# A change to a kernel

A Trainium2 kernel in Tile. Each change is traced through the code before it is run; then its result is given, and at the end why.

## The inputs

From the reference program:

~~~python
D_MODEL = 1024
BATCH = 1
SEQ = 256
DEPTH = 2
GRID_W = 64
CTX_LEN = 256
N_EVEN = (DEPTH + 1) // 2
N_ODD = DEPTH // 2
EPS = 1e-6
A_CH = D_MODEL // 2
CONV_K = 31
B_CH = D_MODEL // 2
B_HEADS = 8
B_HD = B_CH // B_HEADS
CHUNK = 128
IN_E = 2 * A_CH + 2 * B_CH
QK_NOPE = 128
QK_ROPE = 64
V_HD = 128
MLA_HEADS = D_MODEL // V_HD
Q_RANK = 384
KV_RANK = 256
IN_O = Q_RANK + KV_RANK + QK_ROPE
ROPE_AXIS = QK_ROPE // 2
ROPE_FREQS = ROPE_AXIS // 2
ROPE_BASE = 10000.0
Q_BLOCK = 128
ATTN_SCALE = (QK_NOPE + QK_ROPE) ** -0.5
D_FF = 2816
N_EXPERTS = 8
TOP_K = 2
D_EXPERT = 3584
DEPTH_2 = 1
HEAD_DIM = 64
ATTN_SCALE_2 = HEAD_DIM ** -0.5
SWA_HEADS = 8
SWA_KV_HEADS = 2
SWA_WINDOW = 128
SWA_Q = SWA_HEADS * HEAD_DIM
SWA_KV = SWA_KV_HEADS * HEAD_DIM
SSM_WIDTH = 512
SSM_GROUP = 16
SSM_GROUPS = SSM_WIDTH // SSM_GROUP
SSM_STATE = 64
DT_MIN = 0.001
DT_MAX = 0.1
MOBA_HEADS = 8
MOBA_KV_HEADS = 2
MOBA_BLOCK = 256
MOBA_TOPK = 3
MOBA_Q_CHUNK = 64
MOBA_Q = MOBA_HEADS * HEAD_DIM
def setup_inputs(seed=0):
    out = dict(first_inputs(seed))
    for name, value in second_inputs(seed + 1).items():
        if name != "x":
            out[name + "_2"] = value
    return out
def setup_inputs(seed=0):
    import zlib
    import numpy as np
    out = dict(_drawn_inputs(seed))
    spreads = {}
    factors = {'e_conv_b': 8.0,
     'e_ln_a_g': 7.093,
     'e_ln_a_b': 7.167,
     'e_ln_v_g': 8.0,
     'e_ln_v_b': 8.0,
     'e_b_s': 8.0,
     'o_g_q': 8.0,
     'o_g_kv': 8.0,
     'norm_mix_2': 5.911,
     'sinks_2': 77.425,
     'lam_re_2': 64.0,
     'lam_im_2': 37.52,
     'log_step_2': 39.384,
     'b_re_2': 52.28,
     'b_im_2': 53.024,
     'c_re_2': 52.872,
     'c_im_2': 51.68,
     'norm_ffn_2': 8.721,
     'norm_final_2': 22.541}
    for name, (base, spread) in spreads.items():
        noise = np.random.default_rng([zlib.crc32(name.encode()), seed]).standard_normal(out[name].shape)
        drawn = base * np.exp(spread * noise) if base else spread * noise
        out[name] = __import__('jax').numpy.asarray(drawn.astype(out[name].dtype))
    for name, factor in factors.items():
        out[name] = (out[name] * factor).astype(out[name].dtype)
    return out
~~~

## The kernel

This version passes the check below. Parts that the changes do not touch are left out, as marked.

~~~python
import math
from contextlib import ExitStack
from itertools import chain
import numpy as np
import concourse.bass as bass
import concourse.tile as tile
from concourse import mybir
from concourse.bass import ds
F32 = mybir.dt.float32
F32R = mybir.dt.float32r
I32 = mybir.dt.int32
AF = mybir.ActivationFunctionType
ALU = mybir.AluOpType
AX = mybir.AxisListType
ET = mybir.EngineType
# ... lines 16 to 21 left out
        self.at = {}
        self.parts = []
# ... lines 24 to 26 left out
        self.at[name] = (self.n, arr.shape[1])
# ... lines 28 to 38 left out
def pack(inp):
# ... lines 40 to 63 left out
    xs = np.stack([f["x"][0, :128], f["x"][0, 128:], f["ctx"][0, :128], f["ctx"][0, 128:]], axis=1)
# ... lines 65 to 79 left out
    out["eff13"] = np.stack([np.concatenate([blk(w1, slice(c * 128, c * 128 + 128)),
                                             blk(w3, slice(c * 128, c * 128 + 128))], axis=1) for c in range(22)])
    u = []
    for c0, c1 in FF_GROUPS:
        for d in range(2):
            for c in range(c0, c1, 2):
                u.append(blk(w2[c * 128:(c + 2) * 128], slice(d * 512, d * 512 + 512)))
# ... lines 87 to 91 left out
    for cs in (kv, np.arange(384)):
        for h in range(2):
            u.append(blk(w[h * 512:(h + 1) * 512], cs))
# ... lines 95 to 97 left out
    out["ouqn"] = np.stack([np.concatenate(nope[4 * i:4 * i + 4], axis=1) for i in range(2)])
    rp = []
    for c in range(4):
        for pm in (np.arange(64), perm):
            rp.append(blk(w, np.concatenate([2 * c * 192 + 128 + pm, (2 * c + 1) * 192 + 128 + pm])))
    out["ouqr"] = np.stack([np.concatenate(rp[4 * i:4 * i + 4], axis=1) for i in range(2)])
    w = f["o_w_ukv"][0]
    kc = [blk(w, slice(h * 256, h * 256 + 128)) for h in range(8)]
    vc = [blk(w, np.concatenate([np.arange(h * 256 + 128, h * 256 + 256) for h in range(4 * b, 4 * b + 4)]))
          for b in range(2)]
    out["oukv"] = np.stack([np.concatenate(vc, axis=1), np.concatenate(kc, axis=1)])
# ... lines 109 to 113 left out
    moe = np.empty((8, 42, 128, 2048), np.float32)
    for e in range(8):
        for b in range(7):
            cs = slice(b * 512, (b + 1) * 512)
            for z, w in enumerate((w1[e], w3[e])):
                for h in range(2):
                    moe[e, b * 4 + z * 2 + h] = blk(w[h * 512:(h + 1) * 512], cs)
        for u in range(14):
            moe[e, 28 + u] = blk(w2[e][u * 256:(u + 1) * 256])
    out["moe"] = moe
    r8 = np.arange(8, dtype=np.float32)
    tri = (r8[None, :] < r8[:, None]).astype(np.float32)
    out["cmoe"] = np.concatenate([
        np.broadcast_to(tri.reshape(1, 64), (128, 64)), np.broadcast_to(r8, (128, 8)),
# ... lines 128 to 134 stand in the diff
        z = np.zeros((2, 64, 16, 2, 16), np.float32)
        for g in range(2):
            z[g, :, :, g, :] = v[:, g].transpose(1, 0, 2)
        return z.reshape(128, 512)
    out["ssmp"] = np.stack([pad_states(f["b_re_2"][0]), pad_states(f["b_im_2"][0]),
                            pad_states(f["c_re_2"][0].transpose(0, 2, 1)),
                            pad_states(f["c_im_2"][0].transpose(0, 2, 1))], axis=1)
    w = f["w_in_2"][0]
    hd = lambda o, c: np.concatenate([np.arange(o + c * 64, o + c * 64 + 64),
                                      np.arange(o + (c + 4) * 64, o + (c + 4) * 64 + 64)])
    ch = [np.arange(768 + c * 128, 896 + c * 128) for c in range(4)]
    ch += [np.arange(512, 640)] + [hd(0, c) for c in range(4)]
    ch += [np.arange(1792, 1920)] + [hd(1280, c) for c in range(4)]
    out["w2in"] = np.stack([np.concatenate([blk(w, ch[2 * i]), blk(w, ch[2 * i + 1])], axis=1) for i in range(7)]
# ... lines 149 to 155 left out
    for d in range(4):
        u.append(np.concatenate([gch(0, 2 * d), gch(0, 2 * d + 1)], axis=1))
        u.append(np.concatenate([gch(2, 2 * d), gch(2, 2 * d + 1)], axis=1))
        u.append(np.concatenate(two(ws, d) + two(wm, d), axis=1))
    wg = f["w_glu_2"][0]
    for z in range(2):
        u.append(np.concatenate([blk(wg, slice(c * 128 + o, c * 128 + o + 128))
                                 for c in (2 * z, 2 * z + 1) for o in (0, 512)], axis=1))
    for d in range(4):
        u.append(np.concatenate([gch(1, 2 * d), gch(1, 2 * d + 1)], axis=1))
    for d in range(2):
        u.append(np.concatenate(two(wb, 2 * d) + two(wb, 2 * d + 1), axis=1))
    w = f["w_out_2"][0]
    for d in range(2):
        for h in range(2):
            u.append(blk(w[h * 512:(h + 1) * 512], slice(d * 512, d * 512 + 512)))
    out["w2mix"] = np.stack(u)
    w1, w2 = f["w_ff1_2"][0], f["w_ff2_2"][0]
    out["w2ff"] = np.stack([z for i in range(16) for z in (
        np.concatenate([blk(w1, slice(c * 128, c * 128 + 128)) for c in (2 * i, 2 * i + 1)], axis=1),
        blk(w2[i * 256:(i + 1) * 256]))])
    q = np.arange(128, dtype=np.float32)
    own = np.where(q[:, None] >= q[None, :], q[:, None] - q[None, :], np.float32(1e30))
    prev = q[:, None] - q[None, :] + 128
    win = np.where(prev < 128, prev, np.float32(1e30))
    out["dist"] = np.stack([np.concatenate([own, win, own], axis=1), np.concatenate([own, prev, own], axis=1)], axis=1)
    t = np.arange(256)
    pos = np.stack([t // 64, t % 64], axis=1).astype(np.float32)
    inv = (np.float32(10000.0) ** (-np.arange(16, dtype=np.float32) / np.float32(16))).astype(np.float32)
    ang = (pos[:, :, None, None] * inv) * np.ones((1, 1, 2, 1), np.float32)
    cs = np.cos(ang.astype(np.float32)).reshape(256, 64)
    sn = (np.sin(ang.astype(np.float32)) * np.array([-1.0, 1.0], np.float32)[None, None, :, None]).reshape(256, 64)
    out["ropen"] = np.stack([z.reshape(2, 128, 64).transpose(1, 0, 2) for z in (cs, sn)], axis=1)
    out["ropet"] = np.stack([np.concatenate([z.T, z.T], axis=0) for z in (cs, sn)], axis=1)
    return {k: np.ascontiguousarray(v, dtype=np.float32) for k, v in out.items()}
# ... lines 191 to 196 stand in the diff
class K:
    def __init__(self, nc, tc, a, es):
        self.nc, self.tc, self.a, self.es = nc, tc, a, es
        self.spare = None
        self.rings, self.turn = [], 0
    def pool(self, name, bufs=1, **kw):
        return self.es.enter_context(self.tc.tile_pool(name=name, bufs=bufs, **kw))
    def unit(self, src, n=2048):
        if self.spare is not None:
            raw = self.spare()
        else:
            pool, name = self.rings[self.turn % len(self.rings)]
            self.turn += 1
            raw = pool.tile([128, 2048], F32, name=name)
        self.nc.sync.dma_start(raw[:, :n], src)
        return raw
    def split(self, src, n):
        h = self.whl.tile([128, 1024], F32R, name="wh")
        l = self.whl.tile([128, 1024], F32R, name="wl")
        self.nc.scalar.copy(h[:, :n], src)
        self.nc.vector.tensor_sub(l[:, :n], src, h[:, :n].bitcast(F32))
        return h[:, :n], l[:, :n]
    def halves(self, src, n=1024):
        raw = self.unit(src, 2 * n)
        return [self.split(raw[:, h * n:(h + 1) * n], n) for h in range(2)]
    def mm3(self, ps, s, m, first, last):
        mm = self.nc.tensor.matmul
        mm(ps, s[0], m[0], start=first, stop=False)
        mm(ps, s[0], m[1], start=False, stop=False)
        mm(ps, s[1], m[0], start=False, stop=last)
    def rsqrt(self, v, n):
# ... lines 228 to 236 left out
        for _ in range(3):
# ... lines 238 to 255 left out
        for _ in range(3):
# ... lines 257 to 265 left out
    def four(self):
        return ([self.pO.tile([128, 512], F32, name="psO") for _ in range(2)]
                + [self.pA.tile([128, 512], F32, name="psA") for _ in range(2)])
# ... lines 269 to 273 left out
def run(gen, n=None):
    while n is None or n > 0:
        if next(gen, None) is None:
            return
        n = n and n - 1
def ada_part(k, l, i):
    nc, a = k.nc, k.a
    ps = k.pT.tile([128, 512], F32, name="psT")
    for kc in range(8):
        raw = k.unit(a["w_ada"][l, kc * 128:(kc + 1) * 128, i * 2048:(i + 1) * 2048])
# ... lines 284 to 288 left out
    for j in range(4):
        src = a["b_ada"][l, i * 2048 + j * 512:i * 2048 + (j + 1) * 512].unsqueeze(0)
# ... lines 291 to 293 left out
    pt = k.pT.tile([128, 512], F32, name="psT")
# ... lines 295 to 332 left out
        k.nc.vector.tensor_scalar(d, k.ident, rs, None, op0=ALU.mult)
        return d
def mod_T(k, sums, A, B, H, L, by_tile=True):
# ... lines 336 to 340 left out
    for g, d2 in order:
        sl = slice(g * 256, (g + 1) * 256)
        if g not in dg:
            dg[g] = [sums.diag(2 * g + t) for t in range(2)]
        ps = k.pA.tile([128, 512], F32, name="psA")
# ... lines 346 to 351 left out
        for z in range(2):
            d = 2 * d2 + z
            zs = slice(z * 256, (z + 1) * 256)
# ... lines 355 to 362 left out
def layer0_mixer(k):
# ... lines 364 to 374 left out
    w0 = k.halves(a["ein"][0])
# ... lines 376 to 390 left out
            ps = k.pA.tile([128, 512], F32, name="psA") if c else k.pO.tile([128, 512], F32, name="psO")
# ... lines 392 to 401 left out
    for b in (1, 0):
        pss = [k.pA.tile([128, 512], F32, name="psA") for _ in range(2)] + [
            (k.pA if b else k.pO).tile([128, 512], F32, name="psA" if b else "psO") for _ in range(2)]
        for h in range(2):
            raw = k.unit(a["ein"][4 + 2 * b + h])
            for q in range(2):
                w = k.split(raw[:, q * 1024:(q + 1) * 1024], 1024)
                for kk in range(2):
                    kc = h * 4 + q * 2 + kk
                    sl = slice(kk * 512, (kk + 1) * 512)
                    for t in range(4):
                        ts_ = slice(t * 128, (t + 1) * 128)
# ... lines 414 to 436 left out
    pcv = k.pA.tile([128, 512], F32, name="psA")
# ... lines 438 to 446 left out
        sl = slice(t, t + 256)
# ... lines 448 to 466 left out
    at = []
    for t in range(4):
        ps = (k.pO if t % 2 else k.pT).tile([128, 512], F32, name="psO" if t % 2 else "psT")
# ... lines 470 to 480 left out
        ps = k.pT.tile([128, 512], F32, name="psT")
# ... lines 482 to 484 left out
        nc.scalar.activation(s, ps, AF.Silu, scale=lg[:, c:c + 1], bias=lb[:, c:c + 1])
# ... lines 486 to 489 left out
        ps = k.pA.tile([128, 512], F32, name="psA")
# ... lines 491 to 495 left out
        ps = k.pA.tile([128, 512], F32, name="psA")
# ... lines 497 to 500 left out
    def out_part(d, h, pss, tmajor=False):
        raw = k.unit(a["ewout"][2 * d + h])
# ... lines 503 to 508 left out
        for q, kk, t in idx:
            kc = (1 - h) * 4 + q * 2 + kk
            sl = slice(kk * 512, (kk + 1) * 512)
            ts_ = slice(t * 128, (t + 1) * 128)
            k.mm3(pss[t], (catH[:, kc, ts_], catL[:, kc, ts_]), (ws[q][0][:, sl], ws[q][1][:, sl]),
                  h == 0 and q == 0 and kk == 0, h == 1 and q == 1 and kk == 1)
    pss0 = ([k.pO.tile([128, 512], F32, name="psO") for _ in range(2)]
            + [k.pA.tile([128, 512], F32, name="psA") for _ in range(2)])
# ... lines 517 to 520 left out
    pss1 = ([k.pA.tile([128, 512], F32, name="psA") for _ in range(2)]
            + [k.pO.tile([128, 512], F32, name="psO") for _ in range(2)])
# ... lines 523 to 532 left out
def residual(k, t, d, ps, g, sums=True):
    nc = k.nc
    m = k.tmp.tile([128, 512], F32, name="act", bufs=k.nact)
    sl = slice(d * 512, (d + 1) * 512)
# ... lines 537 to 540 left out
def layer0_ffn(k):
# ... lines 542 to 546 left out
    w0 = k.halves(a["eff13"][0])
# ... lines 548 to 555 left out
    for c0, c1 in FF_GROUPS:
        hid = {}
# ... lines 558 to 561 left out
                ps = k.pA.tile([128, 512], F32, name="psA")
# ... lines 563 to 570 left out
            hH = p.tile([128, 512], F32R, name="hidH")
            hL = p.tile([128, 512], F32R, name="hidL")
# ... lines 573 to 578 left out
        last = c1 == FF_GROUPS[-1][1]
        for d in range(2):
# ... lines 581 to 587 left out
            for c, cc, t in idx:
                if c not in ws:
                    raw = k.unit(a["eff2"][un + (c - c0) // 2], 1024)
# ... lines 591 to 595 left out
                ts_ = slice(t * 128, (t + 1) * 128)
# ... lines 597 to 604 left out
    k.nc.scalar.activation(H, ps, AF.Identity, scale=g)
    k.nc.vector.scalar_tensor_tensor(L, ps, g, H.bitcast(F32), op0=ALU.mult, op1=ALU.subtract)
def layer1_attention(k):
# ... lines 608 to 617 left out
    w0 = k.halves(a["owin"][0], 768)
# ... lines 619 to 622 left out
    def w_in(b, ntile, widths):
        pss = [k.pA.tile([128, 512], F32, name="psA") for _ in range(2)]
        if ntile == 4:
            pss += [k.pO.tile([128, 512], F32, name="psO") for _ in range(2)]
        for h in range(2):
            ws = k.halves(a["owin"][2 * b + h], 768) if b + h else w0
            run(ada, 1)
            for q, w in enumerate(ws):
                for kk in range(2):
                    kc = h * 4 + q * 2 + kk
                    for t in range(ntile):
                        sl = slice(kk * 384, kk * 384 + widths[t])
                        ts_ = slice(t * 128, (t + 1) * 128)
# ... lines 636 to 638 left out
    def latent(pss, width, g, name):
# ... lines 640 to 650 left out
        H = p.tile([128, nch, n * 128], F32R, name=name + "H", tag=tag, bufs=2)
        L = p.tile([128, nch, n * 128], F32R, name=name + "L", tag=tag, bufs=2)
        for c in range(nch):
            ps = k.pA.tile([128, 512], F32, name="psA")
# ... lines 655 to 672 left out
    raw = k.unit(a["oukv"][0])
    v = k.big.tile([128, 4, 1024], F32, name="xTH")
    for b in range(2):
        w = k.split(raw[:, b * 1024:(b + 1) * 1024], 1024)
        for t in range(4):
            ps = k.pA.tile([128, 512], F32, name="psA")
            for kc in range(2):
                sl = slice(kc * 512, (kc + 1) * 512)
                ts_ = slice(t * 128, (t + 1) * 128)
                k.mm3(ps, (kvT[0][:, kc, ts_], kvT[1][:, kc, ts_]), (w[0][:, sl], w[1][:, sl]), kc == 0, kc == 1)
            nc.scalar.copy(v[:, t, b * 512:(b + 1) * 512], ps)
    ps = k.pA.tile([128, 512], F32, name="psA")
# ... lines 685 to 688 left out
    raw = k.unit(a["oukv"][1])
# ... lines 690 to 693 left out
            ps = k.pA.tile([128, 512], F32, name="psA")
# ... lines 695 to 700 left out
    for u in range(2):
        raw = k.unit(a["ouqn"][u], 1536)
# ... lines 703 to 705 left out
                ps = k.pA.tile([128, 512], F32, name="psA")
# ... lines 707 to 711 left out
    for u in range(2):
        raw = k.unit(a["ouqr"][u], 1536)
        for b in range(2):
            w = k.split(raw[:, b * 768:(b + 1) * 768], 768)
            ps = k.pA.tile([128, 512], F32, name="psA")
# ... lines 717 to 725 left out
    for c in range(4):
        pts = [p.tile([128, 4, 256], F32, name="PT", bufs=2) for _ in range(2)]
        for qt in range(2):
            qs = slice(qt * 128, (qt + 1) * 128)
            S = [k.pA.tile([128, 512], F32, name="psA") for _ in range(2)]
            for z in range(2):
                nc.tensor.matmul(S[z], qT[:, 2 * c + z, qs], kT[:, 2 * c + z, :], start=True, stop=False)
            for z in range(2):
                zs = slice(z * 64, (z + 1) * 64)
                nc.tensor.matmul(S[z], qr[zs, c, qs], kpT[zs, :], start=False, stop=True)
            for z in range(2):
                P = softmax(k, S[z], ATT_SCALE)
                pt = k.pT.tile([128, 512], F32, name="psT")
# ... lines 739 to 741 left out
        for z in range(2):
            h = 2 * c + z
            po = k.pO.tile([128, 512], F32, name="psO")
# ... lines 745 to 760 left out
    pb = k.pO.tile([128, 512], F32, name="psO")
# ... lines 762 to 765 left out
    pl = [k.pO.tile([128, 512], F32, name="psO") for _ in range(2)]
    for d in range(2):
        pss = [k.pA.tile([128, 512], F32, name="psA") for _ in range(2)]
        for h in range(2):
            raw = k.unit(a["owo"][2 * d + h])
# ... lines 771 to 774 left out
            for q, kk, t in idx:
                kc = h * 4 + q * 2 + kk
                sl = slice(kk * 512, (kk + 1) * 512)
                ts_ = slice(t * 128, (t + 1) * 128)
# ... lines 779 to 798 left out
ALL_ENGINES = [ET.SP, ET.PE, ET.DVE, ET.Activation, ET.Pool]
def moe(k):
    nc, a = k.nc, k.a
    p = k.es.enter_context(k.tc.tile_pool(name="moe", bufs=1))
    cm = k.cm
    tri = cm[:, 0:64].rearrange("p (a b) -> p a b", a=8)
    r8 = cm[:, 64:72]
# ... lines 806 to 811 left out
    def order(v, lead, name):
# ... lines 813 to 816 left out
        b0, b1 = v.unsqueeze(n).to_broadcast(sh), v.unsqueeze(n + 1).to_broadcast(sh)
        nc.vector.tensor_tensor(big, b0, b1, op=ALU.is_gt)
        nc.vector.tensor_tensor(eq, b0, b1, op=ALU.is_equal)
        tr = tri if n == 1 else tri.unsqueeze(1).to_broadcast(sh)
# ... lines 821 to 823 left out
        nc.vector.tensor_reduce(rk, big, axis=AX.X, op=ALU.add)
# ... lines 825 to 829 left out
    ps = k.pA.tile([128, 512], F32, name="psA")
    for i, m in enumerate((U, ones)):
# ... lines 832 to 840 left out
    S0 = p.tile([128, 2, 256], F32R, name="S", bufs=2)
# ... lines 842 to 848 left out
    perm = p.tile([128, 8, 8], F32, name="perm")
    nc.vector.tensor_tensor(perm, er.unsqueeze(1).to_broadcast([128, 8, 8]), r8.unsqueeze(2).to_broadcast([128, 8, 8]),
                            op=ALU.is_equal)
    info = p.tile([128, 24], F32, name="info")
    w2 = p.tile([128, 8, 8], F32, name="permw")
    for i, v in enumerate((r8, pc[:, 2, :])):
        nc.vector.tensor_tensor(w2, perm, v.unsqueeze(1).to_broadcast([128, 8, 8]), op=ALU.mult)
        nc.vector.tensor_reduce(info[:, i * 8:(i + 1) * 8], w2, axis=AX.X, op=ALU.add)
    nc.vector.tensor_tensor(led, info[:, 8:16], caps, op=ALU.subtract)
    nc.vector.tensor_scalar(led, led, 0.0, None, op0=ALU.max)
    nc.vector.tensor_reduce(info[:, 16:17], led, axis=AX.X, op=ALU.max)
    infoi = p.tile([128, 24], I32, name="infoi")
    nc.vector.tensor_copy(infoi[:, 0:17], info[:, 0:17])
    def permuted(v, name):
        out = p.tile(sh3, F32, name=name)
        w = p.tile([128, 2, 8, 8], F32, name="permw2")
        nc.vector.tensor_tensor(w, v.unsqueeze(2).to_broadcast([128, 2, 8, 8]),
                                perm.unsqueeze(1).to_broadcast([128, 2, 8, 8]), op=ALU.mult)
        nc.vector.tensor_reduce(out, w, axis=AX.X, op=ALU.add)
        return out
    posr = permuted(pc[:, 0:2, :], "posr")
    selr = permuted(sel, "selr")
    sel1 = p.tile(sh3, F32, name="sel1")
    sel2 = p.tile(sh3, F32, name="sel2")
    nc.vector.tensor_scalar(sel1, rk, 0.0, None, op0=ALU.is_equal)
    nc.vector.tensor_scalar(sel2, rk, 1.0, None, op0=ALU.is_equal)
    m1 = p.tile([128, 2], F32, name="m1")
    nc.vector.tensor_reduce(m1, lg, axis=AX.X, op=ALU.max)
    lw = p.tile(sh3, F32, name="lw")
    nc.vector.tensor_tensor(lw, lg, sel2, op=ALU.mult)
    m2 = p.tile([128, 2], F32, name="m2")
    nc.vector.tensor_reduce(m2, lw, axis=AX.X, op=ALU.add)
# ... lines 881 to 888 left out
    nc.vector.tensor_tensor(gt, sel1, g1.unsqueeze(2).to_broadcast(sh3), op=ALU.mult)
    nc.vector.tensor_tensor(lw, sel2, e2.unsqueeze(2).to_broadcast(sh3), op=ALU.mult)
    nc.vector.tensor_add(gt, gt, lw)
    gater = permuted(gt, "gater")
    def slots(r, base, out, n=128):
        for t in range(2):
            nc.vector.tensor_scalar(out[:, t, :], iota[:, base:base + n], posr[:, t, r:r + 1], selr[:, t, r:r + 1],
                                    op0=ALU.is_equal, op1=ALU.mult)
    def slots_T(S, name):
        pt = k.pA.tile([128, 512], F32, name="psA")
        for t in range(2):
            nc.tensor.transpose(pt[:, t * 128:(t + 1) * 128], S[:, t, :].bitcast(F32), k.ident)
# ... lines 901 to 918 stand in the diff
        H = p.tile([128, 8, 128], F32R, name=name + "H", bufs=bufs)
        L = p.tile([128, 8, 128], F32R, name=name + "L", bufs=bufs)
        for d in range(0, 8, 4):
            src = xf[:, d:d + 4, z * 128:(z + 1) * 128]
            nc.scalar.copy(H[:, d:d + 4, :], src)
            nc.vector.tensor_sub(L[:, d:d + 4, :], src, H[:, d:d + 4, :].bitcast(F32))
        return H, L
    late = []
    def settle():
        while late:
            late.pop()()
    def expert(r, e, xe, ST, mode="add", extra=None):
        xH, xL = xe
        def src(u):
# ... lines 933 to 944 stand in the diff
                pss = []
                if extra is not None:
                    px = k.pA.tile([128, 512], F32, name="psA")
                for z in range(2):
                    ps = k.pA.tile([128, 512], F32, name="psA")
                    for h in range(2):
                        raw = k.unit(src(b * 4 + z * 2 + h))
                        for q in range(2):
                            w = k.split(raw[:, q * 1024:(q + 1) * 1024], 1024)
                            for kk in range(2):
                                kc = h * 4 + q * 2 + kk
                                sl = slice(kk * 512, (kk + 1) * 512)
                                k.mm3(ps, (xH[:, kc, :], xL[:, kc, :]), (w[0][:, sl], w[1][:, sl]), kc == 0, kc == 7)
                        if extra is not None:
                            for kc in range(4 * h, 4 * h + 4):
                                for j in range(4):
                                    o = (kc % 4) * 512 + j * 128
                                    nc.tensor.matmul(px[32 * j:32 * j + 32, z * 128:(z + 1) * 128], xex[:, kc, :],
                                                     raw[:, o:o + 128], start=(kc == 0), stop=(kc == 7))
                    pss.append(ps)
                s = k.tmp.tile([128, 512], F32, name="act", bufs=k.nact)
                nc.scalar.activation(s, pss[0], AF.Silu)
                m = k.tmp.tile([128, 512], F32, name="act2", tag="act", bufs=k.nact)
                nc.vector.tensor_mul(m, s, pss[1])
                if extra is not None:
                    sx = k.tmp.tile([128, 512], F32, name="actx", tag="act", bufs=k.nact)
                    nc.scalar.activation(sx[:, :128], px[:, 0:128], AF.Silu)
                    nc.vector.tensor_mul(sx[:, 128:256], sx[:, :128], px[:, 128:256])
            settle()
            if b > 0:
                for u in (2 * b - 2, 2 * b - 1):
                    raw = k.unit(src(28 + u))
                    for q in range(2):
                        c = u * 2 + q
                        w = k.split(raw[:, q * 1024:(q + 1) * 1024], 1024)
                        cs = slice((c % 4) * 128, (c % 4) * 128 + 128)
                        for d in range(2):
                            sl = slice(d * 512, (d + 1) * 512)
                            k.mm3(po[d], (hid[0][:, cs], hid[1][:, cs]), (w[0][:, sl], w[1][:, sl]), c == 0, c == 27)
                        if extra is not None:
                            for j in range(4):
                                nc.tensor.matmul(po[2][32 * j:32 * j + 32, 0:256], hid[2][:, 32 * (c % 4):32 * (c % 4) + 32],
                                                 raw[:, q * 1024 + j * 256:q * 1024 + (j + 1) * 256],
                                                 start=(c == 0), stop=(c == 27))
            if b < 7:
                pt = k.pA.tile([128, 512], F32, name="psA")
                for q in range(4):
                    nc.tensor.transpose(pt[:, q * 128:(q + 1) * 128], m[:, q * 128:(q + 1) * 128], k.ident)
                hH = p.tile([128, 512], F32R, name=tag + "H", bufs=2)
                hL = p.tile([128, 512], F32R, name=tag + "L", bufs=2)
                nc.scalar.copy(hH, pt)
                nc.vector.tensor_sub(hL, pt, hH.bitcast(F32))
                hid = [hH, hL]
                if extra is not None:
                    pt = k.pA.tile([128, 512], F32, name="psA")
                    nc.tensor.transpose(pt[:, :128], sx[:, 128:256], k.ident)
                    hx = p.tile([128, 128], F32, name="hxx", bufs=2)
                    nc.vector.tensor_copy(hx, pt[:, :128])
                    hid.append(hx)
                yield True
        oHL = []
        for d in range(2):
            oH = p.tile([128, 512], F32R, name="oH", tag=tag + "H", bufs=2)
            oL = p.tile([128, 512], F32R, name="oL", tag=tag + "L", bufs=2)
            o = po[d]
            if mode == "last":
                o = k.tmp.tile([128, 512], F32, name="og", tag="act", bufs=k.nact)
                nc.vector.tensor_mul(o, po[d], k.gate5[:, d * 512:(d + 1) * 512])
            nc.scalar.copy(oH, o)
            nc.vector.tensor_sub(oL, o, oH.bitcast(F32))
            oHL.append((oH, oL))
        if extra is not None:
            oxs = []
            for d in range(2):
                ox = k.tmp.tile([128, 512], F32, name="ox", tag="act", bufs=k.nact)
                nc.gpsimd.memset(ox, 0.0)
                for j in range(2 * d, 2 * d + 2):
                    js = slice(32 * j, 32 * j + 32)
                    nc.scalar.copy(ox[js, (j % 2) * 256:(j % 2) * 256 + 256], po[2][js, 0:256])
                oxs.append(ox)
        def scatter():
            for d in range(2):
                for t in range(2):
                    sl = slice(d * 512, (d + 1) * 512)
                    ps = k.pA.tile([128, 512], F32, name="psA")
                    ts_ = slice(t * 128, (t + 1) * 128)
                    nc.tensor.matmul(ps, ST[:, ts_], oHL[d][0], start=True, stop=False)
                    nc.tensor.matmul(ps, ST[:, ts_], oHL[d][1], start=False, stop=extra is None)
                    if extra is not None:
                        nc.tensor.matmul(ps, SxT[:, ts_], oxs[d], start=False, stop=True)
                    g = gater[:, t, r:r + 1]
                    if mode == "first":
                        nc.vector.tensor_scalar(k.y[:, t, sl], ps, g, None, op0=ALU.mult)
                    elif mode == "last":
                        nc.vector.scalar_tensor_tensor(k.Xx[:, t, sl], ps, g, k.Xx[:, t, sl], op0=ALU.mult, op1=ALU.add)
# ... lines 1040 to 1045 stand in the diff
        return nc.values_load(infoi[0:1, r:r + 1], engines=[ET.SP], min_val=0, max_val=7)
    def pair(r):
        S = new_S()
        for z in range(2):
# ... lines 1050 to 1068 stand in the diff
    for t in range(2):
# ... lines 1070 to 1097 stand in the diff
        n = 512 if z else 1024
        hl = []
        for part in "HL":
# ... lines 1101 to 1107 stand in the diff
        for j in range(0, n, 512):
            k.w0.append([x[:, j:j + 512] for x in hl])
    run(g)
    settle()
    norms = FinalNorms(k, p)
    norms.compute()
    def spare():
# ... lines 1115 to 1122 stand in the diff
                for z in range(2):
                    slots(r, base, S[:, :, z * 128:(z + 1) * 128])
                xe = parts(gather(S), 0)
                run(expert(r, index(r), xe, slots_T(S[:, :, 0:128], f"STf{r}"), "last"))
                settle()
        norms.compute()
    k.spare = None
    return norms.finish()
class FinalNorms:
    def __init__(self, k, p):
        self.k = k
        self.w = k.y
        self.ss = k.sm.tile([128, 8], F32, name="s12")
        self.dg = p.tile([128, 8, 32], F32, name="dg", tag="xex").rearrange("p a b -> p (a b)")
        self.v1 = [k.sm.tile([128, 1], F32, name="va") for _ in range(2)]
    def compute(self):
        k, nc = self.k, self.k.nc
        sv = self.ss.rearrange("p (s t d) -> p s t d", s=2, t=2)
        for d in range(2):
            sl = slice(d * 512, (d + 1) * 512)
            for s, x in enumerate((k.Xx, self.w)):
                for t in range(2):
                    if s:
                        nc.vector.tensor_mul(x[:, t, sl], k.Xx[:, t, sl], k.fg[:, sl])
                    j = k.tmp.tile([128, 512], F32, name="sq", tag="act", bufs=k.nact)
                    nc.scalar.activation(j, x[:, t, sl], AF.Square, accum_out=sv[:, s, t, d:d + 1])
        for t in range(2):
# ... lines 1150 to 1153 left out
            nc.vector.tensor_scalar(self.dg[:, t * 128:(t + 1) * 128], k.ident, k.inv_rms(v2, 1024), None, op0=ALU.mult)
    def finish(self):
        k = self.k
        for t in range(2):
            k.nc.vector.tensor_scalar(k.Xx[:, t, :], self.w[:, t, :], k.inv_rms(self.v1[t], 1024), None, op0=ALU.mult)
        return self.w, [self.dg[:, t * 128:(t + 1) * 128] for t in range(2)]
def softmax(k, S, scale):
    nc = k.nc
    mx = k.sm.tile([128, 1], F32, name="smx")
    nc.vector.reduce_max(mx, S, axis=AX.X)
    nm = k.sm.tile([128, 1], F32, name="snm")
    nc.vector.tensor_scalar(nm, mx, -scale, None, op0=ALU.mult)
    P = k.tmp.tile([128, 512], F32, name="P", tag="act", bufs=k.nact)
    sm = k.sm.tile([128, 1], F32, name="ssum")
    nc.scalar.activation(P, S, AF.Exp, scale=scale, bias=nm, accum_out=sm)
# ... lines 1169 to 1255 left out
        for _ in range(2):
            yield True
    for z, u in enumerate(us):
        ps = k.pA.tile([128, 512], F32, name="psA")
# ... lines 1260 to 1274 left out
def ssm_table(k, cw, i0, n):
    nc = k.nc
    t = [k.tmp.tile([128, 1024], F32, name=nm, tag="xn", bufs=k.nxn) for nm in ("tabC", "tabS", "tabm")]
    C, S, m0 = [v.rearrange("p (i t) -> p i t", i=n) for v in t]
# ... lines 1279 to 1296 left out
def ssm_scan(k, uT):
# ... lines 1298 to 1303 left out
    late = []
    def output():
        c, i, h, py = late.pop()
# ... lines 1307 to 1311 left out
    for c in range(4):
        py = k.pY.tile([128, 512], F32, name="psY")
        for i in range(4):
# ... lines 1315 to 1325 left out
            px = k.pX.tile([128, 512], F32, name="psX")
# ... lines 1327 to 1346 left out
def alibi_attention(k, q, kT, v, dist, h0, sinks, oH, oL):
    nc = k.nc
    for c in range(4):
        po = k.pO.tile([128, 512], F32, name="psO")
        Ss = [k.pS.tile([128, 512], F32, name="psS") for _ in range(2)]
        for qt in range(2):
            for z in range(2):
                zs = slice(z * 64, z * 64 + 64)
                o, n = (0, 128) if qt == 0 else (128, 256)
                nc.tensor.matmul(Ss[z][:, o:o + n], q[zs, c, qt * 128:(qt + 1) * 128], kT[zs, :n], start=True, stop=True)
        for z in range(2):
# ... lines 1358 to 1363 left out
            parts = (slice(0, 128), slice(128, 384))
# ... lines 1365 to 1382 left out
            pt = k.pS.tile([128, 512], F32, name="psS")
# ... lines 1384 to 1388 left out
            zs = slice(z * 64, z * 64 + 64)
# ... lines 1390 to 1394 left out
def second_block(k, W, dg, out):
# ... lines 1396 to 1398 left out
    hx = (xH, xL)
# ... lines 1400 to 1416 left out
    def fetch():
        src = next(seq, None)
# ... lines 1419 to 1427 left out
        for kc in range(n):
            w, sl = qs[kc // 4], slice(kc % 4 * 128, (kc % 4 + 1) * 128)
            k.mm3(ps, (w[0][:, sl], w[1][:, sl]), (m[0][:, kc, :], m[1][:, kc, :]), kc == 0, kc == n - 1)
    def pair(qs, m):
        ps = psG()
        n = len(qs) // 2
        for half in range(2):
            chunk(ps[:, half * 256:(half + 1) * 256], qs[half * n:(half + 1) * n], m)
        return ps
    with ExitStack() as es:
# ... lines 1438 to 1451 left out
        def values():
            ws = load()
            pss = [k.pO.tile([128, 512], F32, name="psO") for _ in range(2)]
            for kc in range(8):
                w = ws[kc // 4]
                sl = slice((kc % 4) * 256, (kc % 4 + 1) * 256)
                for t in range(2):
                    ts_ = slice(t * 128, (t + 1) * 128)
# ... lines 1460 to 1540 left out
        for d in range(2):
            pss = [(k.pS if d else k.pO).tile([128, 512], F32, name="psS" if d else "psO") for _ in range(2)]
            for h in range(2):
# ... lines 1544 to 1547 left out
                for q, kk, t in idx:
                    kc = h * 4 + q * 2 + kk
                    sl = slice(kk * 512, (kk + 1) * 512)
                    ts_ = slice(t * 128, (t + 1) * 128)
# ... lines 1552 to 1557 left out
    with ExitStack() as es:
        k.es = es
        p = k.pool("ff2", 6)
        po = [[k.pO.tile([128, 512], F32, name="psO") for _ in range(2)],
              [k.pS.tile([128, 512], F32, name="psS") for _ in range(2)]]
        hid = {}
        def ff1(u):
# ... lines 1565 to 1568 left out
            H = p.tile([128, 512], F32R, name="fH")
            L = p.tile([128, 512], F32R, name="fL")
# ... lines 1571 to 1573 left out
        def ff2(u):
            ws = load()
            H, L = hid.pop(u)
# ... lines 1577 to 1593 left out
        for t in range(2):
            rows = []
            for d in range(2):
# ... lines 1597 to 1599 left out
                rows.append(p.tile([128, 512], F32, name="row", tag="fH"))
# ... lines 1601 to 1606 left out
def build(nc, tc, a, o):
    with ExitStack() as es0:
# ... lines 1609 to 1613 left out
        k.wraw = k.pool("wraw", 5)
# ... lines 1615 to 1617 left out
        k.Xx = k.const.tile([128, 2, 1024], F32, name="Xx")
        k.cols = k.const.tile([128, a["cols"].shape[1]], F32, name="colst")
        k.ident = k.const.tile([128, 128], F32, name="identt")
# ... lines 1621 to 1651 left out
        with ExitStack() as es1:
# ... lines 1653 to 1659 left out
            extra = k.pool("wraw2", MOE_RING - 5)
# ... lines 1661 to 1688 left out
~~~

## The check

Each version is built for the chip and then run in the instruction-level simulator with its race detector on. The run must end, and the outputs must be finite and agree with the reference within bounds. A version can fail by a data race, a semaphore race, a deadlock, NaN or inf, wrong values, a read of memory that it has not written, or a refusal by the build. The simulator fills memory that was never written with NaN and refuses most reads of bytes that still belong to an earlier tile. Tile gives a tile its slot at its first write; tiles of one tag take their slots in the order in which the code first writes them, while other ready work may be reordered; a deadlock over slots is found when the kernel is built.

## Change 1, to the kernel above

~~~diff
--- before.py
+++ after.py
@@ -128,7 +128,7 @@
         np.triu(np.ones((128, 128), np.float32), 1), np.ones((128, 128), np.float32),
         np.broadcast_to(np.arange(288, dtype=np.float32), (128, 288)),
         np.broadcast_to((r8 == FIRST) * np.float32(1024), (128, 8)),
-        np.broadcast_to(np.where(r8 == 1, CAP1, 128).astype(np.float32), (128, 8))], axis=1)
+        np.broadcast_to(np.array([base_of(r) for r in range(8)], np.float32), (128, 8))], axis=1)
     out["rowf"] = np.stack([f["final_g"], f["norm_final_2"]])
     def pad_states(v):
         v = np.asarray(v, np.float32).reshape(16, 2, 64, 16)
@@ -191,6 +191,10 @@
 FIRST = 0
 MOE_RING = 6
 CAP1 = 160
+SMALL = (5, 6, 7)
+LAST = 7
+def base_of(r):
+    return CAP1 if r == 1 else 64 if r in SMALL else 128
 FF2_ORDER = [0, 2] + [u for i in range(2, 16) for u in (2 * i, 2 * i - 3)] + [29, 31]
 CONV_PE = 14
 FF_GROUPS = ((0, 8), (8, 16), (16, 22))
@@ -901,18 +905,18 @@
         ST = p.tile([128, 256], F32R, name=name, tag="ST", bufs=4)
         nc.scalar.copy(ST, pt[:, :256])
         return ST
-    def gather(S):
-        xf = p.tile([128, 8, 256], F32, name="xf")
+    def gather(S, n=256, name="xf"):
+        xf = p.tile([128, 8, n], F32, name=name)
         for d2 in range(4):
             ps = k.pA.tile([128, 512], F32, name="psA")
             for z in range(2):
                 d = d2 * 2 + z
-                zs = slice(z * 256, (z + 1) * 256)
-                n = 0
+                zs = slice(z * n, (z + 1) * n)
+                i = 0
                 for x in (xnH, xnL):
                     for t in range(2):
-                        nc.tensor.matmul(ps[:, zs], x[:, t, d * 128:(d + 1) * 128], S[:, t, :], start=(n == 0), stop=(n == 3))
-                        n += 1
+                        nc.tensor.matmul(ps[:, zs], x[:, t, d * 128:(d + 1) * 128], S[:, t, :n], start=(i == 0), stop=(i == 3))
+                        i += 1
                 nc.scalar.activation(xf[:, d, :], ps[:, zs], AF.Identity, scale=A[:, d, 0:1], bias=B[:, d, 0:1])
         return xf
     def parts(xf, z, name="xe", bufs=2):
@@ -933,12 +937,11 @@
             if isinstance(e, int):
                 return a["moe"][e, u]
             return a["moe"][ds(e, 1), u].rearrange("o p c -> (o p) c")
-        tag = "hx" if extra is not None else "hid"
+        tag = "hid"
         if extra is not None:
             xex, SxT = extra
-            po = [k.pX.tile([128, 512], F32, name="psX") for _ in range(3)]
-        else:
-            po = [k.pO.tile([128, 512], F32, name="psO") for _ in range(2)]
+        pool, name = (k.pO, "psO") if r == 0 else (k.pX, "psX")
+        po = [pool.tile([128, 512], F32, name=name) for _ in range(2 if extra is None else 3)]
         hid = None
         for b in range(8):
             if b < 7:
@@ -1040,6 +1043,67 @@
                     else:
                         nc.vector.scalar_tensor_tensor(k.y[:, t, sl], ps, g, k.y[:, t, sl], op0=ALU.mult, op1=ALU.add)
         late.append(scatter)
+    def small_expert(r, e, xf, i, Sd, mode="add"):
+        def src(u):
+            return a["moe"][ds(e, 1), u].rearrange("o p c -> (o p) c")
+        xs = slice(i * 64, (i + 1) * 64)
+        po = k.pO.tile([128, 512], F32, name="psO")
+        hid = None
+        for b in range(8):
+            if b < 7:
+                px = k.pA.tile([128, 512], F32, name="psA")
+                for z in range(2):
+                    for h in range(2):
+                        raw = k.unit(src(b * 4 + z * 2 + h))
+                        for kk in range(4):
+                            kc = 4 * h + kk
+                            for t in range(2):
+                                o = kk * 512 + t * 256
+                                nc.tensor.matmul(px[64 * t:64 * t + 64, z * 256:(z + 1) * 256], xf[:, kc, xs],
+                                                 raw[:, o:o + 256], start=(kc == 0), stop=(kc == 7))
+                m = k.tmp.tile([128, 512], F32, name="act", bufs=k.nact)
+                nc.scalar.activation(m[:, 0:256], px[:, 0:256], AF.Silu)
+                nc.vector.tensor_mul(m[:, 256:512], m[:, 0:256], px[:, 256:512])
+                settle()
+            if b > 0:
+                for u in (2 * b - 2, 2 * b - 1):
+                    raw = k.unit(src(28 + u))
+                    for q in range(2):
+                        c = u * 2 + q
+                        w = hid[:, (c % 2) * 128 + (c % 4) // 2 * 64:(c % 2) * 128 + (c % 4) // 2 * 64 + 64]
+                        for t in range(2):
+                            o = q * 1024 + t * 512
+                            nc.tensor.matmul(po[64 * t:64 * t + 64, :], w, raw[:, o:o + 512], start=(c == 0), stop=(c == 27))
+            if b < 7:
+                pt = k.pA.tile([128, 512], F32, name="psA")
+                for q in range(2):
+                    nc.tensor.transpose(pt[:, q * 128:(q + 1) * 128], m[:, 256 + q * 128:256 + (q + 1) * 128], k.ident)
+                hid = p.tile([128, 256], F32, name="hids", bufs=2)
+                nc.scalar.copy(hid, pt[:, :256])
+                yield True
+        settle()
+        o = po
+        if mode == "last":
+            o = k.tmp.tile([128, 512], F32, name="og", tag="act", bufs=k.nact)
+            for t in range(2):
+                ts_ = slice(64 * t, 64 * t + 64)
+                nc.vector.tensor_mul(o[ts_, :], po[ts_, :], k.gate5[ts_, t * 512:(t + 1) * 512])
+        oH = p.tile([128, 512], F32R, name="oH", tag="hidH", bufs=2)
+        oL = p.tile([128, 512], F32R, name="oL", tag="hidL", bufs=2)
+        nc.scalar.copy(oH, o)
+        nc.vector.tensor_sub(oL, o, oH.bitcast(F32))
+        def scatter():
+            for d in range(2):
+                for t in range(2):
+                    sl = slice(d * 512, (d + 1) * 512)
+                    ps = k.pA.tile([128, 512], F32, name="psA")
+                    ts_ = slice(d * 256 + t * 128, d * 256 + (t + 1) * 128)
+                    nc.tensor.matmul(ps, Sd[:, ts_], oH, start=True, stop=False)
+                    nc.tensor.matmul(ps, Sd[:, ts_], oL, start=False, stop=True)
+                    g = gater[:, t, r:r + 1]
+                    y = k.Xx if mode == "last" else k.y
+                    nc.vector.scalar_tensor_tensor(y[:, t, sl], ps, g, y[:, t, sl], op0=ALU.mult, op1=ALU.add)
+        late.append(scatter)
     def new_S():
         return p.tile([128, 2, 256], F32R, name="S", bufs=2)
     def index(r):
@@ -1050,19 +1114,35 @@
             slots(r + z, 0, S[:, :, z * 128:(z + 1) * 128])
         xf = gather(S)
         return [(xf, z, slots_T(S[:, :, z * 128:(z + 1) * 128], f"ST{r + z}")) for z in range(2)]
-    todo = {}
-    def ready(r):
-        if r not in todo:
-            todo.update(zip((r, r + 1), pair(r)))
-        xf, z, ST = todo[r]
-        return parts(xf, z), ST
+    def smalls():
+        S = new_S()
+        for i, r in enumerate(SMALL):
+            slots(r, 0, S[:, :, i * 64:(i + 1) * 64], 64)
+        xf = gather(S, 64 * len(SMALL), "xs")
+        out = []
+        for i in range(len(SMALL)):
+            Sd = p.tile([128, 2, 2, 64], F32R, name="Sd", tag="Sx")
+            for t in range(2):
+                nc.vector.tensor_copy(Sd[:, t], S[:, t, i * 64:(i + 1) * 64].bitcast(F32).unsqueeze(1).to_broadcast([128, 2, 64]))
+            pt = k.pA.tile([128, 512], F32, name="psA")
+            for t in range(2):
+                nc.tensor.transpose(pt[:, t * 128:(t + 1) * 128],
+                                    Sd[:, t].rearrange("p j s -> p (j s)").bitcast(F32), k.ident)
+            Z = p.tile([128, 512], F32R, name="Sz", tag="Sz" if SMALL[i] == LAST else "hxH",
+                       bufs=1 if SMALL[i] == LAST else 2)
+            nc.gpsimd.memset(Z.bitcast(F32), 0.0)
+            for d in range(2):
+                d_ = slice(64 * d, 64 * d + 64)
+                nc.scalar.copy(Z[d_, d * 256:(d + 1) * 256], pt[d_, :256])
+            out.append((xf, i, Z))
+        return out
     xe = parts(gather(S0), 0)
     g = expert(0, FIRST, xe, slots_T(S0[:, :, 0:128], "ST0"), "first")
-    run(g, 5)
+    run(g, 4)
     S = new_S()
     slots(1, 0, S, 256)
     xf = gather(S)
-    xe = parts(xf, 0, "xx", 1)
+    xe = parts(xf, 0)
     xex = p.tile([128, 8, 32], F32, name="xex")
     nc.vector.tensor_copy(xex, xf[:, :, 128:160])
     Sx = p.tile([128, 2, 4, 32], F32R, name="Sx")
@@ -1070,28 +1150,38 @@
         nc.vector.tensor_copy(Sx[:, t], S[:, t, 128:160].bitcast(F32).unsqueeze(1).to_broadcast([128, 4, 32]))
     SxT = slots_T(Sx.rearrange("p t j s -> p t (j s)"), "SxT")
     STx = slots_T(S[:, :, 0:128], "ST1")
-    gx = expert(1, index(1), xe, STx, "add", (xex, SxT.bitcast(F32)))
-    n = 0
-    for r in range(2, 8):
-        xe, ST = ready(r)
-        run(g)
-        g = expert(r, index(r), xe, ST, "last" if r == 7 else "add")
+    todo = {1: expert(1, index(1), xe, STx, "add", (xex, SxT.bitcast(F32)))}
+    run(g, 1)
+    for r, made in zip(SMALL, smalls()):
+        todo[r] = small_expert(r, index(r), *made, "last" if r == LAST else "add")
+    run(g)
+    pairs = {}
+    def start(r):
+        if r in (2, 3, 4):
+            if r not in pairs:
+                pairs.update(zip((r, r + 1), pair(r)))
+            xf, z, ST = pairs[r]
+            todo[r] = expert(r, index(r), parts(xf, z), ST)
+    for one, other in ((1, 5), (2, 6), (3, None), (4, 7)):
+        start(one)
         for b in range(7):
-            run(g, 1)
-            n += 1
-            if n % 5 == 3:
-                run(gx, 1)
-            if r == 7 and b == 0:
-                for t in range(2):
-                    nc.vector.tensor_mul(k.y[:, t, :], k.y[:, t, :], k.gate5)
-                    nc.vector.tensor_add(k.Xx[:, t, :], k.Xx[:, t, :], k.y[:, t, :])
-        if r == 5:
+            run(todo[one], 1)
+            if other is not None and (other != LAST or b > 1):
+                run(todo[other], 1)
+        if one == 3:
             k.gate5 = gate_rows(k, 1, 5, 0)
             k.fg = k.tmp.tile([128, 1024], F32, name="fgr", tag="xn", bufs=k.nxn)
             nc.gpsimd.dma_start(k.fg, a["rowf"][0:1, :].to_broadcast([128, 1024]))
-        if r == 6:
-            run(gx)
-            over = nc.values_load(infoi[0:1, 16:17], engines=ALL_ENGINES, min_val=0, max_val=256)
+        run(todo[one])
+        if other not in (None, LAST):
+            run(todo[other])
+    over = nc.values_load(infoi[0:1, 16:17], engines=ALL_ENGINES, min_val=0, max_val=256)
+    run(todo[LAST], 1)
+    for t in range(2):
+        nc.vector.tensor_mul(k.y[:, t, :], k.y[:, t, :], k.gate5)
+        nc.vector.tensor_add(k.Xx[:, t, :], k.Xx[:, t, :], k.y[:, t, :])
+    run(todo[LAST], 1)
+    g = todo[LAST]
     raw = k.unit(a["w2in"][0])
     k.w0 = []
     for z in range(3):
@@ -1101,7 +1191,7 @@
             if z:
                 hl.append(p.tile([128, 512], F32R, name="w0" + part, tag="hx" + part, bufs=2))
             else:
-                hl.append(p.tile([128, 8, 128], F32R, name="w0" + part, tag="xx" + part, bufs=1).rearrange("p d s -> p (d s)"))
+                hl.append(p.tile([128, 8, 128], F32R, name="w0" + part, tag="xe" + part, bufs=2).rearrange("p d s -> p (d s)"))
         o = (0, 1024, 1536)[z]
         nc.scalar.copy(hl[0], raw[:, o:o + n])
         nc.vector.tensor_sub(hl[1], raw[:, o:o + n], hl[0].bitcast(F32))
@@ -1115,8 +1205,8 @@
         return p.tile([128, 8, 256], F32, name="spare", tag="xf").rearrange("p a b -> p (a b)")
     k.spare = spare
     with k.tc.If(over > 0):
-        for r in range(4):
-            base = CAP1 if r == 1 else 128
+        for r in (0, 1, 2, 3) + SMALL:
+            base = base_of(r)
             cnt = nc.values_load(infoi[0:1, 8 + r:9 + r], engines=ALL_ENGINES, min_val=0, max_val=256)
             with k.tc.If(cnt > base):
                 S = new_S()
~~~

### Trace

1. Hunks in order.
 - `caps` columns: now `base_of(r)`, still 8 wide.
 - Constants: `SMALL`, `LAST`, `base_of`.
 - `gather`: takes a width `n` and a tile name.
 - `expert`: tag always `hid`; accumulators are psO for r == 0, else psX.
 - New `small_expert`: one psO bank, tags `hids`, `hidH`/`hidL`, psA.
 - New `smalls`: tags `xs`, `Sx`, `hxH`, `Sz`.
 - The schedule is rewritten.
 - `w0` z=0 moves from tag `xx` to `xe`.
 - Overflow loop: now ranks 0-3 and 5-7.

2. Is `base_of` known when `pack` calls it? It is a module-level function, resolved at call time, like `CAP1` before it. The bases are 128,160,128,128,128,64,64,64, giving 8 columns. This closes.

3. Can an overflow be missed? There are 512 assignments, at most 256 per expert. `FIRST` is pinned to rank 0 by the 1024 bonus, so the others are sorted from rank 1. The maxima for ranks 1 to 7 are 256, 256, 170, 128, 102, 85, 73. Rank 4 never exceeds 128, so leaving it out of `(0, 1, 2, 3) + SMALL` is sound. A small rank has 64+128 = 192 slots, more than 102. `iota[:, base:base + n]` ends at 160+128 = 288 at most, the iota width. All positions are covered.

4. `gather(S, 192, "xs")`: `zs` runs 0:192 and 192:384, inside 512 columns. The z=0 group ends (i=3) before the start of z=1 clears the bank's bits, and clearing leaves data intact, as the Trainium skill's PSUM page says. `S[:, t, :n]` reads columns 0:192, and the three `slots(..., 64)` calls write exactly those. Columns 192:256 stay unwritten; does anything read them? The Sd copies stop at 192. No unwritten read arises.

5. First product of `small_expert`. `px[64*t:64*t+64, z*256:(z+1)*256]` takes `xf[:, kc, xs]` [128,64] and `raw[:, kk*512+t*256 ...]` [128,256], both F32. Groups t=0 and t=1 interleave, but in quadrants 0-1 and 2-3, and zero regions are per bank × quadrant. Group z=0 finishes at kc=7 before z=1 starts. Both halves of all 128 partitions are written before Silu. `m[64t+s, 256+j]` is hidden unit b*512 + t*256 + j.

6. Transposes: `pt[:, q*128 + 64t + s]` holds unit chunk 2t+q. The ff2 slice is `(c%2)*128 + (c%4)//2*64`. For c%4=0: 0; 1: 128 (q=1,t=0); 2: 64 (q=0,t=1); 3: 192. All match chunk 2t+q. Trips: b=1 takes u=0,1 and c=0..3 with hid of b=0; b=4 takes c=12..15; b=7 takes u=12,13 and c=24..27, stop at 27. `po[64t.., :]` receives output columns t*512.., with start at c=0 in each pair of quadrants. The sums are complete.

7. Scatter matrix. Sd duplicates 64 slots twice, so after the transposes `pt[64j+s, t*128+tok]` is the selection. Z keeps rows 64d..64d+63 only in columns d*256..d*256+255; the memset covers the rest. The product for (d,t) uses `Z[:, d*256+t*128 ...]` with K=128, so the other half contributes 0 × finite. The result is column half d. The shapes and values are right.

8. Is Z's operand legal? The memset writes through `Z.bitcast(F32)` on GpSimd, in SBUF, and the matmul reads F32R. Zero is exact in both views, and Tile tracks the overlapping writes of ScalarE after the memset. Whether a build check requires every writer of an F32R operand to write F32R is something the Trainium skill does not say. No printed line settles it, so it remains a residual risk.

9. Accumulator banks. Expert 0 holds two psO. It finishes in `run(g)` before small 5's psO is first written at its b=1. Small 5 ends before 6 starts, and 6 before 7. Expert 1 holds three psX and ends before expert 2 takes two. `gate_rows` is called while rank 3 holds two psX and no small is active, where previously five accumulator tiles were live. Pressure falls there.

10. `hidH`, two slots. Expert 1 ends with two oH waiting in `late`. `run(todo[5])` does b=7, then the `settle()` before the small's oH emits scatter 1, freeing the slots first. Small 5's own scatter waits until expert 2's b=0 `settle()`, ahead of its hH. Expert 0's scatter goes out at expert 1's b=0. For 4 and 7, scatter 4 is emitted in the next step of small 7. Each allocation comes after the reader that frees its slot, so no cycle forms.

11. Other rings. `ST`, 4 slots: ST0, SxT, ST1, ST2, then ST3 needs ST0, already scattered; ST4 and ST5 need SxT and ST1, scattered in small 5's tail. ST5 from `pair(4)` is written and unused. `Sx`, one slot: the original is read by `SxT` before the first Sd; each Sd is transposed before the next. `xf`: pair(2) serves ranks 2 and 3, and `start(3)` emits its parts before pair(4) reuses the slot. `hxH`: Z5 and Z6 are scattered by expert 3's b=0, before w0. Z7 has its own tag `Sz`.

12. `xe`, two slots: w0 takes one and stays live across the If, where every `parts` needs one. Experts 3 and 4 are finished by then, so the other slot is free; each If trip emits its last reader before the next allocation. Slots come from a free pool, so one standing tile does not block.

13. Does any contribution miss y before gating? Small 7 steps at b=2..6 of the last pair, five steps (its b=0..4). `run(todo[4])` queues scatter 4. The sixth step calls `settle()`, which adds it to y. Only then come `y*gate5` and `Xx += y`. The remaining step and `run(g)` end small 7, and the following `settle()` adds its gated output to Xx. Its `o` multiplies po by gate5 for both halves; gate5 was assigned after rank 3's loop. The first y write, mode "first", is scatter 0, before every add. Order holds.

14. Space. New: xs 8*192*4 = 6144, hids 2048, Sz 2048 bytes. Removed: xxH and xxL, 8192. hxH/hxL stay at 8192 through Z and w0. Net growth is 2048 bytes per partition; the total cannot be formed from printed lines.

15. Weighing. Layout, chunk order, slot order and gating all close by printed lines. What remains are the F32 memset under an F32R operand, 2 KiB of growth, and the slot held by w0 over the If. The riskiest new access is the scatter read of Z's off-diagonal halves, closed by `nc.gpsimd.memset(Z.bitcast(F32), 0.0)`. The forecast is that the version passes; a build refusal is the next likeliest result.

Verdict before the run: it passes the check (chance of passing: 76 in 100).

### Result

The version deadlocked.

~~~text
DeadlockException: Deadlock detected!
Tile raw_22743 (needed by I-22744, InstDMACopy from kernel.py::215) is waiting for a slot of tag 'raw' (without tag= or offset=, a tile's tag is its name) of pool 'wraw' (bufs=5); all of that tag's slots are held by raw_22285, raw_22345, raw_22432, raw_22518, raw_22602.
Tile xeH_14163 (needed by I-14097, BassTileConditionalBlock from kernel.py::1207) is waiting for a slot of tag 'xeH' (without tag= or offset=, a tile's tag is its name) of pool 'moe' (bufs=2); only 1 of that tag's slots is held (by w0H_13992), but this control-flow block can't start until as many are free as its body uses.
If the tiles on a line above must be live at the same time, raise bufs= for their tag or give some of them another tag.
  line 1775, in kernel: with tile.TileContext(nc) as tc:
~~~

## Trying a fix

The second message line carries the cause. The block of `with k.tc.If(over > 0)` needs as many `xeH` slots free as its body uses; the tag has 2, and `w0H_13992` holds one. Each overflow trip calls `parts(gather(S), 0)`, so the body uses both. The change moved `w0` for z=0 from tag `xx` to `xe`, and `k.w0` is read only after the block, so that slot cannot return: a cycle, with `xeL` alike. The five held `raw` tiles are likely loads for later work, stuck behind the block. A repair must keep `w0` off every tag of the body. Restoring `xx` costs 8192 bytes; once small 7 and its scatter are emitted, `xs` (6144) and `Sz` (2048) are idle and hold exactly that.

~~~diff
--- before.py
+++ after.py
@@ -1183,21 +1183,21 @@
     run(todo[LAST], 1)
     g = todo[LAST]
+    run(g)
+    settle()
     raw = k.unit(a["w2in"][0])
     k.w0 = []
-    for z in range(3):
-        n = 512 if z else 1024
-        hl = []
-        for part in "HL":
-            if z:
-                hl.append(p.tile([128, 512], F32R, name="w0" + part, tag="hx" + part, bufs=2))
-            else:
-                hl.append(p.tile([128, 8, 128], F32R, name="w0" + part, tag="xe" + part, bufs=2).rearrange("p d s -> p (d s)"))
-        o = (0, 1024, 1536)[z]
-        nc.scalar.copy(hl[0], raw[:, o:o + n])
-        nc.vector.tensor_sub(hl[1], raw[:, o:o + n], hl[0].bitcast(F32))
-        for j in range(0, n, 512):
-            k.w0.append([x[:, j:j + 512] for x in hl])
-    run(g)
-    settle()
+    wx = p.tile([128, 1536], F32R, name="w0x", tag="xs")
+    wz = p.tile([128, 512], F32R, name="w0z", tag="Sz", bufs=1)
+    for z in range(4):
+        if z == 0:
+            hl = [wx[:, 0:512], wx[:, 512:1024]]
+        elif z == 1:
+            hl = [wx[:, 1024:1536], wz[:, 0:512]]
+        else:
+            hl = [p.tile([128, 512], F32R, name="w0" + part, tag="hx" + part, bufs=2)[:, 0:512] for part in "HL"]
+        o = z * 512
+        nc.scalar.copy(hl[0], raw[:, o:o + 512])
+        nc.vector.tensor_sub(hl[1], raw[:, o:o + 512], hl[0].bitcast(F32))
+        k.w0.append(hl)
     norms = FinalNorms(k, p)
     norms.compute()
~~~

The overflow body uses neither `xs`, `Sz` nor `hx`, so both slots of `xeH` and `xeL` are free when the block starts. The last reads of `xs` and of Z7 are emitted before `w0` is written, and the order of the four pieces is unchanged. No tag grows beyond the changed version. Remaining risks are a fault behind the deadlock: the values and races of the small experts, which have not run yet. Chance of passing: 77 in 100.

The patched version passed the check.

The run confirms that the deadlock is gone and no second fault hid behind it; the patched version was not run on a chip. The patch cures the fault. It moves the code of the `w0` load and split behind the end of small 7, and `w0z` has to wait for the last read of Z7, whose slot it takes. "must keep `w0` off every tag of the body" is too strong: enough further `xe` slots would also leave as many free as the body uses. That `k.w0` is read only after the block guesses at left-out lines.

## Why change 1 failed

The deciding rule comes from the message: a control-flow block cannot start "until as many are free as its body uses". The count is taken for the body as a whole, so a tile that stays live over the block and is not used in it, as `w0` here, has to leave that many slots of its tag free. Before the change `w0` was protected by the separate `xx` tag, which the block's body never used.

On a chip. The build stops while the instructions are being ordered, so no program exists and nothing reaches a chip.

The trace in hindsight. Step 12 went wrong. It set the two facts side by side, that w0 "takes one and stays live across the If, where every `parts` needs one", then closed with "Slots come from a free pool, so one standing tile does not block". That assumes the block takes slots trip by trip, like straight-line code.

A Tile `If` is scheduled as one discrete unit, so slots have to be counted for the whole body. The exact condition is worded only in the message, but the move from `xx` to `xe` in the diff removed the separation between the standing tile and the block.

Step 15 was wrong to say that the slot order closes by printed lines: it rests on step 12. It kept the slot held by w0 over the If only as a residual risk, and named a build refusal rather than a deadlock as the next likeliest result. The F32 memset under an F32R operand, left open in step 8, stands in the patched version, which passed. The recounted numbers of steps 3 and 14 stand: the count bounds, and 6144 + 2048 + 2048 - 8192 = 2048 bytes.

To carry over. When a change gives a tile that lives across a Tile `If` the tag of tiles written inside that block, count the slots that the whole body uses against those left free at its start, not trip by trip.
